# A change to a kernel

A Trainium2 kernel in Tile. Each change is traced through the code before it is run; then its result is given, and at the end why.

## The inputs

From the reference program:

~~~python
D_MODEL = 1024
BATCH = 1
SEQ = 2048
DEPTH = 2
HEAD_DIM = 64
ATTN_WIDTH = D_MODEL
N_Q_HEADS = ATTN_WIDTH // HEAD_DIM
N_KV_HEADS = N_Q_HEADS // 4
Q_PER_KV = N_Q_HEADS // N_KV_HEADS
KV_WIDTH = N_KV_HEADS * HEAD_DIM
WINDOW = 128
ATTN_BLOCK = 128
D_INNER = D_MODEL
SSM_HEAD_DIM = 64
N_SSM_HEADS = D_INNER // SSM_HEAD_DIM
N_SSM_GROUPS = 2
SSM_HEADS_PER_GROUP = N_SSM_HEADS // N_SSM_GROUPS
D_STATE = 128
CONV_WIDTH = 4
CHUNK = 128
CONV_CH = D_INNER + 2 * N_SSM_GROUPS * D_STATE
MIX_WIDTH = ATTN_WIDTH + D_INNER
IN_SPLITS = tuple(int(s) for s in np.cumsum([ATTN_WIDTH, KV_WIDTH, KV_WIDTH, ATTN_WIDTH, D_INNER, CONV_CH]))
IN_WIDTH = IN_SPLITS[-1] + N_SSM_HEADS
DEEPNORM_ALPHA = (2.0 * DEPTH) ** 0.25
DEEPNORM_BETA = (8.0 * DEPTH) ** -0.25
LN_EPS = 1e-5
RMS_EPS = 1e-5
kernel_name = "hybrid_swa_sink_ssd_deepnorm"
_drawn_inputs = setup_inputs
def setup_inputs(seed: int = 0) -> dict:
    key = jax.random.key(seed)
    ks = jax.random.split(key, 12)
    f32 = jnp.float32
    x = jax.random.normal(ks[0], (BATCH, SEQ, D_MODEL), f32)
    w_in = jax.random.normal(ks[1], (DEPTH, D_MODEL, IN_WIDTH), f32) * D_MODEL ** -0.5
    conv_w = jax.random.normal(ks[2], (DEPTH, CONV_WIDTH, CONV_CH), f32) * CONV_WIDTH ** -0.5
    conv_b = jax.random.normal(ks[3], (DEPTH, CONV_CH), f32) * 0.02
    dt0 = jnp.exp(jax.random.uniform(ks[4], (DEPTH, N_SSM_HEADS), f32) * (jnp.log(0.1) - jnp.log(0.001)) + jnp.log(0.001))
    dt_bias = dt0 + jnp.log(-jnp.expm1(-dt0))
    a_log = jnp.log(jax.random.uniform(ks[5], (DEPTH, N_SSM_HEADS), f32, 1.0, 16.0))
    d_skip = 1.0 + 0.1 * jax.random.normal(ks[6], (DEPTH, N_SSM_HEADS), f32)
    ssm_norm_w = 1.0 + 0.02 * jax.random.normal(ks[7], (DEPTH, D_INNER), f32)
    sinks = jax.random.normal(ks[8], (DEPTH, N_Q_HEADS), f32)
    w_out = jax.random.normal(ks[9], (DEPTH, MIX_WIDTH, D_MODEL), f32) * (MIX_WIDTH ** -0.5 * DEEPNORM_BETA)
    ln_g = 1.0 + 0.02 * jax.random.normal(ks[10], (DEPTH, D_MODEL), f32)
    ln_b = 0.02 * jax.random.normal(ks[11], (DEPTH, D_MODEL), f32)
    return {"x": x, "w_in": w_in, "conv_w": conv_w, "conv_b": conv_b, "dt_bias": dt_bias,
            "a_log": a_log, "d_skip": d_skip, "ssm_norm_w": ssm_norm_w, "sinks": sinks,
            "w_out": w_out, "ln_g": ln_g, "ln_b": ln_b}
def setup_inputs(seed=0):
    import zlib
    import numpy as np
    out = dict(_drawn_inputs(seed))
    spreads = {}
    factors = {'conv_b': 5.864, 'ssm_norm_w': 8.0, 'sinks': 67.087}
    for name, (base, spread) in spreads.items():
        noise = np.random.default_rng([zlib.crc32(name.encode()), seed]).standard_normal(out[name].shape)
        drawn = base * np.exp(spread * noise) if base else spread * noise
        out[name] = __import__('jax').numpy.asarray(drawn.astype(out[name].dtype))
    for name, factor in factors.items():
        out[name] = (out[name] * factor).astype(out[name].dtype)
    return out
~~~

## The kernel

This version passes the check below.

~~~python
from contextlib import ExitStack
import numpy as np
import concourse.bass as bass
import concourse.tile as tile
from concourse import mybir
from concourse.masks import make_identity
from concourse._compat import with_exitstack
F32 = mybir.dt.float32
F32R = mybir.dt.float32r
BF16 = mybir.dt.bfloat16
U8 = mybir.dt.uint8
AF = mybir.ActivationFunctionType
ALU = mybir.AluOpType
AX = mybir.AxisListType
P = 128
D = 1024
SEQ = 2048
DEPTH = 2
CH = 512
NCH = SEQ // CH
NB = CH // P
KT = D // P
ALPHA = (2.0 * DEPTH) ** 0.25
EPS = 1e-5
NEG = -1.0e30
WP = 512
GB = 1
@with_exitstack
def trunk(ctx, tc, a):
    nc = tc.nc
    PS = bass.MemoryType.PSUM
    const = ctx.enter_context(tc.tile_pool(name="const", bufs=1))
    lay = ctx.enter_context(tc.tile_pool(name="lay", bufs=2))
    xp = ctx.enter_context(tc.tile_pool(name="xp", bufs=1))
    wp = ctx.enter_context(tc.tile_pool(name="wp", bufs=3))
    ap_ = ctx.enter_context(tc.tile_pool(name="attn", bufs=2))
    sp = ctx.enter_context(tc.tile_pool(name="ssm", bufs=1))
    tp = ctx.enter_context(tc.tile_pool(name="tmp", bufs=2))
    sm = ctx.enter_context(tc.tile_pool(name="small", bufs=2))
    dram = ctx.enter_context(tc.tile_pool(name="dram", bufs=1, space=bass.MemoryType.DRAM))
    ps_acc = ctx.enter_context(tc.tile_pool(name="ps_acc", bufs=4, space=PS))
    ps_cm = ctx.enter_context(tc.tile_pool(name="ps_cm", bufs=2, space=PS))
    ps_mx = ctx.enter_context(tc.tile_pool(name="ps_mx", bufs=2, space=PS))
    def bank(pool, name):
        return pool.tile([P, 512], F32, name=name, tag="bank")
    h_dram = [dram.tile([CH, D], F32, name=f"h{c}") for c in range(NCH)]
    def w_load(src, n):
        t = wp.tile([P, WP], F32, name="wr")
        t = t[:, 0:n]
        nc.sync.dma_start(out=t if len(src.shape) == 2 else t.rearrange("p (k n) -> p k n", k=src.shape[1]), in_=src)
        return t
    ident = const.tile([P, P], F32, name="ident")
    make_identity(nc, ident)
    triu = const.tile([P, P], F32, name="triu")
    nc.sync.dma_start(out=triu, in_=a["triu"])
    triq = const.tile([P, P], F32, name="triq")
    nc.vector.tensor_scalar(out=triq, in0=triu, scalar1=0.25, scalar2=None, op0=ALU.mult)
    ones = const.tile([P, P], F32, name="ones")
    nc.vector.memset(ones, 1.0)
    low = const.tile([P, P], U8, name="low")
    nc.vector.tensor_copy(out=low, in_=w_load(a["low"], P))
    dh = const.tile([P, 16], F32, name="dh")
    nc.sync.dma_start(out=dh, in_=a["dh"])
    selc = const.tile([P, NB, P], F32R, name="selc")
    selc_f = w_load(a["selc"], 512)
    nc.vector.tensor_copy(out=selc, in_=selc_f.rearrange("p (c l) -> p c l", c=NB))
    zero = wp.tile([P, WP], F32, name="wr")[:, 0:192]
    nc.vector.memset(zero, 0.0)
    mhalf = const.tile([P, NB], F32, name="mhalf")
    nc.vector.memset(mhalf, -0.5)
    vw = []
    for i in range(3):
        pair = []
        for s in "hl":
            t = const.tile([P, 192], F32R, name=f"vw{s}{i}")
            nc.vector.tensor_copy(out=t, in_=zero)
            pair.append(t)
        vw.append(pair)
    kcar = [const.tile([P, 2, P], F32R, name=f"kc{i}") for i in range(4)]
    state = [const.tile([P, 512], F32, name=f"st{i}") for i in range(2)]
    halo = const.tile([P, 12, 3], F32, name="halo")
    cnt = {"w": 0, "vw": 0}
    def split(dst_h, dst_l, src, eng):
        if eng == "act":
            nc.scalar.copy(out=dst_h, in_=src)
        elif eng == "pool":
            nc.gpsimd.tensor_copy(out=dst_h, in_=src)
        else:
            nc.vector.tensor_copy(out=dst_h, in_=src)
        nc.vector.tensor_tensor(out=dst_l, in0=src, in1=dst_h.bitcast(F32), op=ALU.subtract)
    def w_split(dsrc, n, scale=None):
        src = w_load(dsrc, n)
        h = wp.tile([P, WP], F32R, name="wh")
        l = wp.tile([P, WP], F32R, name="wl")
        hs, ls = h[:, 0:n], l[:, 0:n]
        if scale is None:
            cnt["w"] += 1
            split(hs, ls, src, "act")
        else:
            nc.scalar.activation(out=hs, in_=src, func=AF.Copy, scale=scale)
            nc.vector.scalar_tensor_tensor(out=ls, in0=src, scalar=scale, in1=hs.bitcast(F32),
                                           op0=ALU.mult, op1=ALU.subtract)
        return hs, ls
    def layer_consts(L):
        c = {}
        t = lay.tile([P, 64], F32, name="rows")
        nc.sync.dma_start(out=t, in_=a["rows"][L])
        c["dtb"] = t[:, 0:16]
        c["aexp"] = lay.tile([P, 16], F32, name="aexp")
        nc.scalar.activation(out=c["aexp"], in_=t[:, 16:32], func=AF.Exp)
        c["dsk"] = lay.tile([P, 16], F32, name="dsk")
        nc.vector.tensor_scalar(out=c["dsk"], in0=t[:, 32:48], scalar1=0.5, scalar2=None, op0=ALU.mult)
        c["nsink"] = lay.tile([P, 16], F32, name="nsink")
        nc.vector.tensor_scalar(out=c["nsink"], in0=t[:, 48:64], scalar1=-1.0, scalar2=None, op0=ALU.mult)
        c["conv"] = lay.tile([P, 12, 5], F32, name="conv")
        nc.sync.dma_start(out=c["conv"], in_=a["conv"][L])
        c["nw"] = lay.tile([P, 8], F32, name="nw")
        nc.sync.dma_start(out=c["nw"], in_=a["nw"][L])
        return c
    def x_tiles():
        xh = [xp.tile([P, 4, CH], F32R, name=f"xh{i}") for i in range(2)]
        xl = [xp.tile([P, 4, CH], F32R, name=f"xl{i}") for i in range(2)]
        return xh, xl
    def stage_x(L, c):
        xh, xl = x_tiles()
        if L == 0:
            for k in range(KT):
                src = w_load(a["xT"][c][:, k, :], CH)
                split(xh[k // 4][:, k % 4, :], xl[k // 4][:, k % 4, :], src, "act")
        else:
            for b in range(NB):
                for kk in range(2):
                    r = w_load(h_dram[c][b * P:(b + 1) * P, kk * 512:(kk + 1) * 512], 512)
                    ps = bank(ps_mx, "ps_xt")
                    for k in range(4):
                        o = k * P
                        nc.tensor.transpose(out=ps[:, k * P:(k + 1) * P], in_=r[:, o:o + P], identity=ident)
                    pv = ps.rearrange("p (k t) -> p k t", k=4)
                    split(xh[kk][:, :, b * P:(b + 1) * P], xl[kk][:, :, b * P:(b + 1) * P], pv, "act")
        X = [(xh[k // 4][:, k % 4, :], xl[k // 4][:, k % 4, :]) for k in range(KT)]
        racc = []
        for b in range(NB):
            r = xp.tile([P, D], F32, name=f"racc{b}")
            src = a["xtok"][c * CH + b * P:c * CH + (b + 1) * P, :] if L == 0 else h_dram[c][b * P:(b + 1) * P, :]
            nc.sync.dma_start(out=r, in_=src)
            racc.append(r)
        return X, racc
    def proj_cm(X, wsrc, ps):
        for half in range(2):
            wh, wl = w_split(wsrc[:, half * 4:half * 4 + 4, :], 512)
            for kk in range(4):
                k = half * 4 + kk
                xh, xl = X[k]
                s = slice(kk * P, (kk + 1) * P)
                nc.tensor.matmul(out=ps, lhsT=wh[:, s], rhs=xh, start=(k == 0), stop=False)
                nc.tensor.matmul(out=ps, lhsT=wh[:, s], rhs=xl, start=False, stop=False)
                nc.tensor.matmul(out=ps, lhsT=wl[:, s], rhs=xh, start=False, stop=(k == KT - 1))
    def proj_tok(X, banks, k, wh, wl):
        for b in range(NB):
            xh, xl = X[k]
            s = slice(b * P, (b + 1) * P)
            nc.tensor.matmul(out=banks[b], lhsT=xh[:, s], rhs=wh, start=(k == 0), stop=False)
            nc.tensor.matmul(out=banks[b], lhsT=xh[:, s], rhs=wl, start=False, stop=False)
            nc.tensor.matmul(out=banks[b], lhsT=xl[:, s], rhs=wh, start=False, stop=(k == KT - 1))
    def stage_vdt(L, lc, X):
        banks = [bank(ps_acc, "ps_v") for _ in range(NB)]
        for k in range(KT):
            wh, wl = w_split(a["wvdt"][L][:, k, :], 272)
            proj_tok(X, [t[:, 0:272] for t in banks], k, wh, wl)
        vr = []
        dtr = sm.tile([P, NB, 16], F32, name="dtr", bufs=1)
        for b in range(NB):
            nc.vector.tensor_tensor(out=dtr[:, b, :], in0=banks[b][:, 256:272], in1=lc["dtb"], op=ALU.add)
            v = ap_.tile([P, 256], F32, name="vr", bufs=5)
            nc.scalar.copy(out=v, in_=banks[b][:, 0:256])
            vr.append(v)
        x = dtr.rearrange("p b h -> p (b h)")
        def t64(name):
            return sm.tile([P, 64], F32, name=name, bufs=1 if name[:2] in ("sp", "dt") and name not in ("dte", "dth") else 2)
        e, s, s2, q = t64("sp_e"), t64("sp_s"), t64("sp_s2"), t64("sp_q")
        nc.scalar.activation(out=e, in_=x, func=AF.Abs)
        nc.scalar.activation(out=e, in_=e, func=AF.Exp, scale=-1.0)
        nc.vector.tensor_scalar(out=s, in0=e, scalar1=2.0, scalar2=None, op0=ALU.add)
        nc.vector.reciprocal(out=s, in_=s)
        nc.vector.tensor_tensor(out=s, in0=s, in1=e, op=ALU.mult)
        nc.vector.tensor_tensor(out=s2, in0=s, in1=s, op=ALU.mult)
        nc.vector.tensor_scalar(out=q, in0=s2, scalar1=1.0 / 15, scalar2=None, op0=ALU.mult)
        for n in (13, 11, 9, 7, 5, 3):
            nc.vector.scalar_tensor_tensor(out=q, in0=q, scalar=1.0 / n, in1=s2, op0=ALU.add, op1=ALU.mult)
        nc.vector.scalar_tensor_tensor(out=q, in0=q, scalar=1.0, in1=s, op0=ALU.add, op1=ALU.mult)
        nc.vector.tensor_scalar(out=s, in0=x, scalar1=0.0, scalar2=None, op0=ALU.max)
        dt = t64("dt")
        nc.vector.scalar_tensor_tensor(out=dt, in0=q, scalar=2.0, in1=s, op0=ALU.mult, op1=ALU.add)
        da = sm.tile([P, 2, NB, 16], F32, name="da", bufs=1)
        nc.vector.scalar_tensor_tensor(out=da[:, 0], in0=dt.rearrange("p (b h) -> p b h", b=NB), scalar=-1.0,
                                       in1=lc["aexp"].unsqueeze(1).broadcast_to([P, NB, 16]),
                                       op0=ALU.mult, op1=ALU.mult)
        nc.vector.tensor_copy(out=da[:, 1], in_=da[:, 0])
        daf = da.rearrange("p u b h -> p (u b h)")
        ps = bank(ps_mx, "ps_da")
        nc.tensor.matmul(out=ps[:, 0:64], lhsT=triu, rhs=daf[:, 0:64], start=True, stop=True)
        nc.tensor.matmul(out=ps[:, 64:128], lhsT=ones, rhs=daf[:, 0:64], start=True, stop=True)
        nc.tensor.matmul(out=ps[:, 128:256], lhsT=daf, rhs=triu, start=True, stop=True)
        d = {}
        d["nacs"] = t64("nacs")
        nc.vector.tensor_scalar(out=d["nacs"], in0=ps[:, 0:64], scalar1=-1.0, scalar2=None, op0=ALU.mult)
        d["expA"] = t64("expA")
        nc.scalar.activation(out=d["expA"], in_=ps[:, 0:64], func=AF.Exp)
        nc.vector.tensor_scalar(out=d["expA"], in0=d["expA"], scalar1=0.5, scalar2=None, op0=ALU.mult)
        d["cdec"] = t64("cdec")
        nc.scalar.activation(out=d["cdec"], in_=ps[:, 64:128], func=AF.Exp)
        d["dte"] = t64("dte")
        nc.vector.tensor_tensor(out=d["dte"], in0=ps[:, 64:128], in1=d["nacs"], op=ALU.add)
        nc.scalar.activation(out=d["dte"], in_=d["dte"], func=AF.Exp)
        nc.vector.scalar_tensor_tensor(out=d["dte"], in0=d["dte"], scalar=0.25, in1=dt, op0=ALU.mult, op1=ALU.mult)
        d["dth"] = t64("dth")
        nc.vector.tensor_scalar(out=d["dth"], in0=dt, scalar1=0.5, scalar2=None, op0=ALU.mult)
        at = sm.tile([P, P], F32R, name="acsT")
        nc.vector.tensor_copy(out=at, in_=ps[:, 128:256])
        nc.vector.tensor_tensor(out=at[64:128], in0=ps[64:128, 128:256], in1=at.bitcast(F32)[64:128], op=ALU.subtract)
        d["acsT"] = at
        return vr, d
    def stage_k(L, c, pr, X):
        ps = bank(ps_cm, "ps_k")
        proj_cm(X, a["wcm"][L, pr], ps)
        kts = []
        for i in range(2):
            kv = 2 * pr + i
            kt = ap_.tile([P, 2, P + CH], F32R, name="kt", bufs=2)
            kf = kt.bitcast(F32)
            s, o = (slice(0, 64), slice(64, 128)) if i == 0 else (slice(64, 128), slice(0, 64))
            if c > 0:
                nc.gpsimd.tensor_copy(out=kt[:, :, 0:P], in_=kcar[kv].bitcast(F32))
            nc.scalar.copy(out=kt[s, 0, P:], in_=ps[s])
            nc.vector.tensor_tensor(out=kt[s, 1, P:], in0=ps[s], in1=kf[s, 0, P:], op=ALU.subtract)
            nc.scalar.copy(out=kt[o, 0, P:], in_=ps[s])
            nc.vector.tensor_copy(out=kt[o, 1, P:], in_=kf[s, 1, P:])
            nc.gpsimd.tensor_copy(out=kcar[kv], in_=kf[:, :, CH:CH + P])
            kts.append(kt)
        return kts
    def silu2(ps, name, pool, tag, bufs):
        th = tp.tile([P, 512], F32, name="th", bufs=1)
        nc.scalar.activation(out=th, in_=ps, func=AF.Tanh, scale=0.5)
        z = pool.tile([P, 512], F32, name=name, tag=tag, bufs=bufs)
        nc.vector.scalar_tensor_tensor(out=z, in0=th, scalar=1.0, in1=ps, op0=ALU.add, op1=ALU.mult)
        return z
    def proj_a(L, kv, X):
        qs, zs = [], []
        for j in range(2):
            ps = bank(ps_cm, "ps_q")
            proj_cm(X, a["wcm"][L, 2 + kv * 2 + j], ps)
            q = ap_.tile([P, 2, CH], F32R, name="q", bufs=3)
            qf = q.bitcast(F32)
            u, v = slice(0, 64), slice(64, 128)
            nc.scalar.activation(out=q[u, 0], in_=ps[u], func=AF.Copy, scale=0.125)
            nc.scalar.activation(out=q[v, 1], in_=ps[v], func=AF.Copy, scale=0.125)
            nc.vector.scalar_tensor_tensor(out=q[v, 0], in0=ps[u], scalar=0.125, in1=qf[u, 0],
                                           op0=ALU.mult, op1=ALU.subtract)
            nc.vector.scalar_tensor_tensor(out=q[u, 1], in0=ps[v], scalar=0.125, in1=qf[v, 1],
                                           op0=ALU.mult, op1=ALU.subtract)
            qs.append(q)
        for j in range(2):
            ps = bank(ps_cm, "ps_z")
            proj_cm(X, a["wcm"][L, 10 + kv * 2 + j], ps)
            zs.append(silu2(ps, "zsa", ap_, "zsa", 3))
        return qs, zs
    def v_window(v, kv):
        w = vw[cnt["vw"] % 3]
        cnt["vw"] += 1
        s = v[:, kv * 64:(kv + 1) * 64]
        nc.gpsimd.tensor_copy(out=w[0][:, 64:128], in_=s)
        nc.gpsimd.tensor_tensor(out=w[1][:, 64:128], in0=s, in1=w[0].bitcast(F32)[:, 64:128], op=ALU.subtract)
        return w
    def mix_a(L, lc, c, kv, vr, vprev, kt, qs, zs, mixt):
        bias = ap_.tile([P, 4, P], F32, name="bias", bufs=1)
        nc.sync.dma_start(out=bias, in_=a["bias"][kv])
        ns = lc["nsink"][:, kv * 4:kv * 4 + 4]
        wprev = v_window(vprev, kv) if c > 0 else None
        for b in range(NB):
            first = c == 0 and b == 0
            s4 = tp.tile([P, 4, P], F32, name="e4", bufs=3)
            if first:
                nc.gpsimd.memset(s4, NEG)
            blk = slice(b * P, (b + 1) * P)
            for j in range(2):
                ps = bank(ps_mx, "ps_s").rearrange("p (h u k) -> p h u k", h=2, u=2)
                for i in range(2):
                    if first:
                        ko, ks = ps[:, i, 1, :], slice(P, 2 * P)
                    else:
                        ko, ks = ps[:, i].rearrange("p u k -> p (u k)"), slice(b * P, b * P + 2 * P)
                    nc.tensor.matmul(out=ko, lhsT=qs[j][:, i, blk], rhs=kt[:, 0, ks], start=True, stop=False)
                    nc.tensor.matmul(out=ko, lhsT=qs[j][:, i, blk], rhs=kt[:, 1, ks], start=False, stop=True)
                sj = s4[:, 2 * j:2 * j + 2, :]
                if not first:
                    nc.scalar.copy(out=sj, in_=ps[:, :, 0, :])
                nc.vector.copy_predicated(out=sj, mask=low.unsqueeze(1).broadcast_to([P, 2, P]), data=ps[:, :, 1, :])
            m = sm.tile([P, 4], F32, name="m")
            for h in range(4):
                nc.vector.tensor_tensor_reduce(out=s4[:, h, :], in0=s4[:, h, :], in1=bias[:, h, :], scale=1.0,
                                               scalar=-3.0e38, op0=ALU.add, op1=ALU.max, accum_out=m[:, h:h + 1])
            nm = sm.tile([P, 4], F32, name="nm")
            nc.vector.scalar_tensor_tensor(out=nm, in0=m, scalar=-1.0, in1=ns, op0=ALU.mult, op1=ALU.min)
            es = sm.tile([P, 4], F32, name="es")
            nc.vector.tensor_tensor(out=es, in0=nm, in1=ns, op=ALU.subtract)
            nc.scalar.activation(out=es, in_=es, func=AF.Exp)
            den = sm.tile([P, 4], F32, name="den")
            for h in range(4):
                nc.scalar.activation(out=s4[:, h, :], in_=s4[:, h, :], func=AF.Exp, bias=nm[:, h:h + 1],
                                     accum_out=den[:, h:h + 1])
            nc.vector.tensor_tensor(out=den, in0=den, in1=es, op=ALU.add)
            nc.vector.reciprocal(out=den, in_=den)
            nc.vector.scalar_tensor_tensor(out=s4, in0=s4, scalar=0.5, in1=den.unsqueeze(2).broadcast_to([P, 4, P]),
                                           op0=ALU.mult, op1=ALU.mult)
            pt = bank(ps_mx, "ps_pt")
            for h in range(4):
                nc.tensor.transpose(out=pt[:, h * P:(h + 1) * P], in_=s4[:, h, :], identity=ident)
            ph = tp.tile([P, 4, P], F32R, name="fh")
            pl = tp.tile([P, 4, P], F32R, name="fl")
            split(ph, pl, pt.rearrange("p (h q) -> p h q", h=4), "act")
            wcur = v_window(vr[b], kv)
            terms = []
            if not first:
                gh = tp.tile([P, 4, P], F32R, name="gh", bufs=GB)
                gl = tp.tile([P, 4, P], F32R, name="gl", bufs=GB)
                for o, i in ((gh, ph), (gl, pl)):
                    nc.gpsimd.affine_select(out=o, in_=i.bitcast(F32), pattern=[[0, 4], [-1, P]],
                                            compare_op=ALU.is_ge, fill=0.0, base=-1, channel_multiplier=1)
                for i in (ph, pl):
                    nc.gpsimd.affine_select(out=i, in_=i.bitcast(F32), pattern=[[0, 4], [1, P]],
                                            compare_op=ALU.is_ge, fill=0.0, base=0, channel_multiplier=-1)
                terms += [(wprev[0], gh), (wprev[1], gh), (wprev[0], gl)]
            terms += [(wcur[0], ph), (wcur[1], ph), (wcur[0], pl)]
            po = bank(ps_mx, "ps_o")[:, 0:256].rearrange("p (j q) -> p j q", j=2)
            n = 0
            for w, pp in terms:
                for i in range(2):
                    nc.tensor.matmul(out=po, lhsT=w[:, 64 - 64 * i:192 - 64 * i],
                                     rhs=pp[:, i::2, :], start=(n == 0), stop=(n == 2 * len(terms) - 1))
                    n += 1
            t = tp.tile([P, 2, P], F32, name="yy")
            for j in range(2):
                nc.vector.tensor_tensor(out=t[:, j, :], in0=po[:, j, :], in1=zs[j][:, blk], op=ALU.mult)
            e0 = (kv % 2) * 2
            nc.scalar.copy(out=mixt[b][:, 0, e0:e0 + 2, :], in_=t)
            nc.vector.tensor_tensor(out=mixt[b][:, 1, e0:e0 + 2, :], in0=t,
                                    in1=mixt[b].bitcast(F32)[:, 0, e0:e0 + 2, :], op=ALU.subtract)
            wprev = wcur
    def new_mixt():
        return [xp.tile([P, 2, 4, P], F32R, name="mixt", bufs=4) for _ in range(NB)]
    def out_proj(L, grp, mixt, racc, evac, nw=None):
        for dh in range(2):
            banks = [bank(ps_acc, "ps_out") for _ in range(NB)]
            for e in range(4):
                wh, wl = w_split(a["wo"][L, grp, dh][:, e, :], 512, None if nw is None else nw[:, e:e + 1])
                for b in range(NB):
                    mh, ml = mixt[b][:, 0, e, :], mixt[b][:, 1, e, :]
                    nc.tensor.matmul(out=banks[b], lhsT=mh, rhs=wh, start=(e == 0), stop=False)
                    nc.tensor.matmul(out=banks[b], lhsT=mh, rhs=wl, start=False, stop=False)
                    nc.tensor.matmul(out=banks[b], lhsT=ml, rhs=wh, start=False, stop=(e == 3))
            for b in range(NB):
                evac(b, racc[b][:, dh * 512:(dh + 1) * 512], banks[b])
    def proj_s(L, lc, c, g, X, d):
        o = {}
        cl = {}
        xs_tok = sp.tile([P, NB, 512], F32, name="xs_tok")
        bt = [sp.tile([P, NB, P], F32R, name=f"bt{s}") for s in "hl"]
        for i in (4, 5, 0, 1, 2, 3):
            ti = g * 6 + i
            ps = bank(ps_cm, "ps_xbc")
            proj_cm(X, a["wcm"][L, 18 + ti], ps)
            raw = sp.tile([P, CH + 3], F32, name="craw", bufs=2)
            if c == 0:
                nc.gpsimd.memset(raw[:, 0:3], 0.0)
            else:
                nc.gpsimd.tensor_copy(out=raw[:, 0:3], in_=halo[:, ti, :])
            nc.scalar.copy(out=raw[:, 3:], in_=ps)
            nc.gpsimd.tensor_copy(out=halo[:, ti, :], in_=raw[:, CH:CH + 3])
            cw = lc["conv"][:, ti, :]
            acc = sp.tile([P, CH], F32, name="cacc", bufs=2)
            nc.scalar.activation(out=acc, in_=ps, func=AF.Identity, scale=cw[:, 3:4], bias=cw[:, 4:5])
            for j in range(3):
                nc.vector.scalar_tensor_tensor(out=acc, in0=raw[:, j:j + CH], scalar=cw[:, j:j + 1], in1=acc,
                                               op0=ALU.mult, op1=ALU.add)
            th = tp.tile([P, 512], F32, name="th", bufs=1)
            nc.scalar.activation(out=th, in_=acc, func=AF.Tanh, scale=0.5)
            nc.vector.scalar_tensor_tensor(out=acc, in0=th, scalar=1.0, in1=acc, op0=ALU.add, op1=ALU.mult)
            cl[i] = acc
            if i != 5:
                pt = bank(ps_mx, "ps_xt2")
                for b in range(NB):
                    nc.tensor.transpose(out=pt[:, b * P:(b + 1) * P], in_=acc[:, b * P:(b + 1) * P], identity=ident)
                pv = pt.rearrange("p (b n) -> p b n", b=NB)
                if i == 4:
                    split(bt[0], bt[1], pv, "act")
                else:
                    nc.scalar.copy(out=xs_tok[:, :, i * P:(i + 1) * P], in_=pv)
            else:
                ch_, cl_ = [sp.tile([P, CH], F32R, name=f"ct{s}") for s in "hl"]
                split(ch_, cl_, acc, "act")
                pc = bank(ps_mx, "ps_cb")
                for b in range(NB):
                    s = slice(b * P, (b + 1) * P)
                    nc.tensor.matmul(out=pc[:, s], lhsT=cl[4][:, s], rhs=acc[:, s], start=True, stop=True)
                cbm = sp.tile([P, NB, P], F32, name="cbm")
                nc.vector.tensor_tensor(out=cbm, in0=pc.rearrange("p (b l) -> p b l", b=NB),
                                        in1=triq.unsqueeze(1).broadcast_to([P, NB, P]), op=ALU.mult)
                o["cbm"] = cbm
                o["ct"] = (ch_, cl_)
        o["bt"] = bt
        o["xs"] = xs_tok
        banks = [bank(ps_acc, "ps_zs") for _ in range(NB)]
        for k in range(KT):
            wh, wl = w_split(a["wz"][L, g][:, k, :], 512)
            proj_tok(X, banks, k, wh, wl)
        o["zs"] = [silu2(banks[b], "zss", sp, "zss", 4) for b in range(NB)]
        return o
    def mix_s(L, lc, c, g, d, o, mixt):
        sel = [sp.tile([P, 4, P], F32R, name=f"sel{u}") for u in range(2)]
        for u in range(2):
            h0 = g * 8 + u * 4
            nc.gpsimd.tensor_tensor(out=sel[u], in0=d["acsT"].bitcast(F32).unsqueeze(1).broadcast_to([P, 4, P]),
                                    in1=dh[:, h0:h0 + 4].unsqueeze(2).broadcast_to([P, 4, P]), op=ALU.mult)
        ssq = sm.tile([P, NB], F32, name="ssq")
        for b in range(NB):
            blk = slice(b * P, (b + 1) * P)
            hs = slice(b * 16 + g * 8, b * 16 + g * 8 + 8)
            first = c == 0 and b == 0
            last = c == NCH - 1 and b == NB - 1
            xs = o["xs"][:, b, :].rearrange("p (h q) -> p h q", h=8)
            def bc(t):
                return t.unsqueeze(2).broadcast_to([P, 8, 64])
            xdt = tp.tile([P, 8, 64], F32, name="xx")
            nc.gpsimd.tensor_tensor(out=xdt, in0=xs, in1=bc(d["dth"][:, hs]), op=ALU.mult)
            yd = None
            es = []
            for u in range(2):
                pe = bank(ps_mx, "ps_e")
                nc.tensor.matmul(out=pe, lhsT=selc[:, b, :], rhs=sel[u], start=True, stop=True)
                e4 = tp.tile([P, 4, P], F32, name="e4", bufs=3)
                for h in range(4):
                    q = b * 16 + g * 8 + u * 4 + h
                    nc.vector.tensor_scalar(out=e4[:, h, :], in0=pe[:, h * P:(h + 1) * P],
                                            scalar1=d["nacs"][:, q:q + 1], scalar2=0.0, op0=ALU.add, op1=ALU.min)
                nc.scalar.activation(out=e4, in_=e4, func=AF.Exp)
                eng = nc.vector if u == 0 else nc.gpsimd
                eng.tensor_tensor(out=e4, in0=e4, in1=o["cbm"][:, b, :].unsqueeze(1).broadcast_to([P, 4, P]),
                                  op=ALU.mult)
                es.append(e4)
            yd = bank(ps_mx, "ps_yd")
            for h in range(8):
                nc.tensor.matmul(out=yd[:, h * 64:(h + 1) * 64], lhsT=es[h // 4][:, h % 4, :], rhs=xdt[:, h, :],
                                 start=True, stop=True)
            y = tp.tile([P, 512], F32, name="yy", bufs=2)
            yv = y.rearrange("p (h q) -> p h q", h=8)
            nc.gpsimd.tensor_tensor(out=yv, in0=xs, in1=bc(lc["dsk"][:, g * 8:g * 8 + 8]), op=ALU.mult)
            nc.vector.tensor_tensor(out=y, in0=y, in1=yd, op=ALU.add)
            if not first:
                sh = tp.tile([P, 512], F32R, name="gh", bufs=GB)
                sl = tp.tile([P, 512], F32R, name="gl", bufs=GB)
                split(sh, sl, state[g], "act")
                yo = bank(ps_mx, "ps_yo")
                ch_, cl_ = o["ct"]
                nc.tensor.matmul(out=yo, lhsT=ch_[:, blk], rhs=sh, start=True, stop=False)
                nc.tensor.matmul(out=yo, lhsT=ch_[:, blk], rhs=sl, start=False, stop=False)
                nc.tensor.matmul(out=yo, lhsT=cl_[:, blk], rhs=sh, start=False, stop=True)
                t1 = tp.tile([P, 8, 64], F32, name="xx")
                nc.vector.tensor_tensor(out=t1, in0=yo.rearrange("p (h q) -> p h q", h=8), in1=bc(d["expA"][:, hs]),
                                        op=ALU.mult)
                nc.gpsimd.tensor_tensor(out=yv, in0=yv, in1=t1, op=ALU.add)
            if not last:
                xd = tp.tile([P, 8, 64], F32, name="xx")
                nc.gpsimd.tensor_tensor(out=xd, in0=xs, in1=bc(d["dte"][:, hs]), op=ALU.mult)
                xh = tp.tile([P, 512], F32R, name="fh")
                xl = tp.tile([P, 512], F32R, name="fl")
                split(xh, xl, xd.rearrange("p h q -> p (h q)"), "act")
                stp = bank(ps_mx, "ps_st")
                bh, bl = o["bt"]
                nc.tensor.matmul(out=stp, lhsT=bh[:, b, :], rhs=xh, start=True, stop=False)
                nc.tensor.matmul(out=stp, lhsT=bh[:, b, :], rhs=xl, start=False, stop=False)
                nc.tensor.matmul(out=stp, lhsT=bl[:, b, :], rhs=xh, start=False, stop=True)
                sv = state[g].rearrange("p (h q) -> p h q", h=8)
                if first:
                    nc.vector.tensor_copy(out=state[g], in_=stp)
                else:
                    nc.gpsimd.tensor_tensor(out=sv, in0=sv, in1=bc(d["cdec"][:, hs]), op=ALU.mult)
                    nc.vector.tensor_tensor(out=state[g], in0=state[g], in1=stp, op=ALU.add)
            nc.gpsimd.tensor_tensor(out=y, in0=y, in1=o["zs"][b], op=ALU.mult)
            junk = tp.tile([P, 512], F32, name="th", bufs=1)
            nc.scalar.activation(out=junk, in_=y, func=AF.Square, accum_out=ssq[:, b:b + 1])
            pg = bank(ps_mx, "ps_g")
            for e in range(4):
                nc.tensor.transpose(out=pg[:, e * P:(e + 1) * P], in_=y[:, e * P:(e + 1) * P], identity=ident)
            split(mixt[b][:, 0], mixt[b][:, 1], pg.rearrange("p (e t) -> p e t", e=4), "act")
        rstd = sm.tile([P, NB], F32, name="rstd")
        nc.vector.tensor_scalar(out=rstd, in0=ssq, scalar1=1.0 / 2048, scalar2=EPS, op0=ALU.mult, op1=ALU.add)
        nc.gpsimd.tensor_tensor(out=rstd, in0=rstd, in1=mhalf, op=ALU.pow)
        nc.vector.tensor_scalar(out=rstd, in0=rstd, scalar1=0.5, scalar2=None, op0=ALU.mult)
        return rstd
    def norm_store(L, c, racc):
        for b in range(NB):
            r = racc[b]
            st = sm.tile([P, 2, 6], F32, name="bst")
            for i in range(2):
                nc.vector.bn_stats(out=st[:, i, :], in_=r[:, i * 512:(i + 1) * 512])
            mv = sm.tile([P, 2], F32, name="bmv")
            nc.vector.bn_aggr(out=mv, in_=st)
            rs = sm.tile([P, 1], F32, name="brs")
            nc.vector.tensor_scalar(out=rs, in0=mv[:, 1:2], scalar1=EPS, scalar2=None, op0=ALU.add)
            nc.gpsimd.tensor_tensor(out=rs, in0=rs, in1=mhalf[:, 0:1], op=ALU.pow)
            nc.vector.tensor_scalar(out=r, in0=r, scalar1=mv[:, 0:1], scalar2=rs, op0=ALU.subtract, op1=ALU.mult)
        for i in range(2):
            cs = slice(i * 512, (i + 1) * 512)
            gt = w_load(a["lng"][L][:, cs], 512)
            bt = w_load(a["lnb"][L][:, cs], 512)
            for b in range(NB):
                r = racc[b][:, cs]
                nc.gpsimd.tensor_tensor(out=r, in0=r, in1=gt, op=ALU.mult)
                nc.gpsimd.tensor_tensor(out=r, in0=r, in1=bt, op=ALU.add)
                if L == DEPTH - 1:
                    dst = a["out"][c * CH + b * P:c * CH + (b + 1) * P, cs]
                else:
                    dst = h_dram[c][b * P:(b + 1) * P, cs]
                nc.sync.dma_start(out=dst, in_=r)
    for L in range(DEPTH):
        lc = layer_consts(L)
        vprev = None
        for c in range(NCH):
            X, racc = stage_x(L, c)
            vr, d = stage_vdt(L, lc, X)
            for half in range(2):
                kts = stage_k(L, c, half, X)
                mixt = new_mixt()
                for i in range(2):
                    kv = half * 2 + i
                    qs, zs = proj_a(L, kv, X)
                    mix_a(L, lc, c, kv, vr, vprev, kts[i], qs, zs, mixt)
                def ev_a(b, r, ps, half=half):
                    if half == 0:
                        nc.vector.scalar_tensor_tensor(out=r, in0=r, scalar=ALPHA, in1=ps, op0=ALU.mult, op1=ALU.add)
                    else:
                        nc.vector.tensor_tensor(out=r, in0=r, in1=ps, op=ALU.add)
                out_proj(L, half, mixt, racc, ev_a)
                o = proj_s(L, lc, c, half, X, d)
                mixt = new_mixt()
                rstd = mix_s(L, lc, c, half, d, o, mixt)
                def ev_s(b, r, ps, rstd=rstd):
                    nc.vector.scalar_tensor_tensor(out=r, in0=ps, scalar=rstd[:, b:b + 1], in1=r,
                                                   op0=ALU.mult, op1=ALU.add)
                out_proj(L, 2 + half, mixt, racc, ev_s, lc["nw"][:, half * 4:half * 4 + 4])
            vprev = vr[NB - 1]
            norm_store(L, c, racc)
def _layout(x, w_in, conv_w, conv_b, dt_bias, a_log, d_skip, ssm_norm_w, sinks, w_out, ln_g, ln_b):
    f = np.float32
    x = np.asarray(x, f)[0]
    w_in = np.asarray(w_in, f)
    w_out = np.asarray(w_out, f)
    A = {}
    A["xT"] = x.T.reshape(KT, P, NCH, CH).transpose(2, 1, 0, 3)
    A["xtok"] = x
    cols = [1024 + 128 * i for i in range(2)] + [128 * i for i in range(8)] + [1536 + 128 * i for i in range(8)]
    for g in range(2):
        cols += [3584 + g * 512 + 128 * i for i in range(4)] + [4608 + g * 128, 4864 + g * 128]
    wk = w_in.reshape(DEPTH, KT, P, -1).transpose(0, 2, 1, 3)
    A["wcm"] = np.stack([wk[:, :, :, s:s + P] for s in cols], 1)
    A["wvdt"] = np.concatenate([wk[..., 1280:1536], wk[..., 5120:5136]], -1)
    A["wz"] = np.stack([wk[..., 2560 + g * 512:3072 + g * 512] for g in range(2)], 1)
    A["wo"] = w_out.reshape(DEPTH, 4, 4, P, 2, 512).transpose(0, 1, 4, 3, 2, 5)
    rows = np.concatenate([np.asarray(t, f) for t in (dt_bias, a_log, d_skip, sinks)], 1)
    A["rows"] = np.broadcast_to(rows[:, None, :], (DEPTH, P, 64))
    cv = np.concatenate([np.asarray(conv_w, f), np.asarray(conv_b, f)[:, None, :]], 1)
    order = []
    for g in range(2):
        order += [g * 512 + 128 * i for i in range(4)] + [1024 + g * 128, 1280 + g * 128]
    A["conv"] = np.stack([cv[:, :, s:s + P] for s in order], 1).transpose(0, 3, 1, 2)
    A["nw"] = np.asarray(ssm_norm_w, f).reshape(DEPTH, 8, P).transpose(0, 2, 1)
    A["lng"] = np.broadcast_to(np.asarray(ln_g, f)[:, None, :], (DEPTH, P, D))
    A["lnb"] = np.broadcast_to(np.asarray(ln_b, f)[:, None, :], (DEPTH, P, D))
    slopes = np.exp2(-8.0 * np.arange(1, 17, dtype=f) / 16).astype(f)
    i = np.arange(P)
    dist = ((i[:, None] - i[None, :]) % P).astype(f)
    A["bias"] = (-(slopes.reshape(4, 1, 4, 1) * dist[None, :, None, :])).astype(f)
    A["triu"] = (i[:, None] <= i[None, :]).astype(f)
    A["low"] = (i[None, :] <= i[:, None]).astype(f)
    r = np.arange(P)
    A["dh"] = (r[:, None] % 16 == np.arange(16)[None, :]).astype(f)
    A["selc"] = np.repeat(((r[:, None] % 64) // 16 == np.arange(4)[None, :]).astype(f), P, axis=1)
    return {k: np.ascontiguousarray(v) for k, v in A.items()}
def kernel(**inputs):
    import concourse.bacc as bacc
    from concourse.bass_utils import run_bass_kernel_spmd
    nc = bacc.Bacc("TRN2", target_bir_lowering=False, num_devices=1)
    arrays = _layout(**inputs)
    a = {n: nc.dram_tensor(n, v.shape, mybir.dt.from_np(v.dtype), kind="ExternalInput").ap()
         for n, v in arrays.items()}
    a["out"] = nc.dram_tensor("out", (SEQ, D), F32, kind="ExternalOutput").ap()
    with tile.TileContext(nc) as tc:
        trunk(tc, a)
    r = run_bass_kernel_spmd(nc, [arrays], core_ids=[0])
    return r.results[0]["out"].reshape(1, SEQ, D)
~~~

## The check

Each version is built for the chip and then run in the instruction-level simulator with its race detector on. The run must end, and the outputs must be finite and agree with the reference within bounds. A version can fail by a data race, a semaphore race, a deadlock, NaN or inf, wrong values, a read of memory that it has not written, or a refusal by the build. The simulator fills memory that was never written with NaN and refuses most reads of bytes that still belong to an earlier tile. Tile gives a tile its slot at its first write; tiles of one tag take their slots in the order in which the code first writes them, while other ready work may be reordered; a deadlock over slots is found when the kernel is built. The race detector takes semaphore waits and drains, with what follows from them, as order. Queue order serves between TensorE's matmuls and transposes, except in the row-tile case below; on another engine it does not order a compute instruction's write after an earlier compute instruction's read, whatever the distance. It also counts as data races, when nothing orders them, two engines on one PSUM bank and 32-partition quadrant, reads included; two matmuls from different row tiles of one tiling mode into one bank and quadrant; and two Pool instructions in which different Q7 cores both read or both write the same 16 partitions, the cores being counted from each operand's start partition. A wait on an engine's compute instruction covers its earlier compute instructions. Most reads of SBUF or PSUM bytes last written under another tensor's name are refused, padding included.

## Change 1, to the kernel above

~~~diff
--- before.py
+++ after.py
@@ -25,6 +25,8 @@
 NEG = -1.0e30
 WP = 512
 GB = 1
+CB = 4
+PJ = 3
 @with_exitstack
 def trunk(ctx, tc, a):
     nc = tc.nc
@@ -38,9 +40,9 @@
     tp = ctx.enter_context(tc.tile_pool(name="tmp", bufs=2))
     sm = ctx.enter_context(tc.tile_pool(name="small", bufs=2))
     dram = ctx.enter_context(tc.tile_pool(name="dram", bufs=1, space=bass.MemoryType.DRAM))
-    ps_acc = ctx.enter_context(tc.tile_pool(name="ps_acc", bufs=4, space=PS))
-    ps_cm = ctx.enter_context(tc.tile_pool(name="ps_cm", bufs=2, space=PS))
-    ps_mx = ctx.enter_context(tc.tile_pool(name="ps_mx", bufs=2, space=PS))
+    ps_pj = ctx.enter_context(tc.tile_pool(name="ps_pj", bufs=PJ, space=PS))
+    ps_mx = ctx.enter_context(tc.tile_pool(name="ps_mx", bufs=8 - PJ, space=PS))
+    ps_acc = ps_cm = ps_pj
     def bank(pool, name):
         return pool.tile([P, 512], F32, name=name, tag="bank")
     h_dram = [dram.tile([CH, D], F32, name=f"h{c}") for c in range(NCH)]
@@ -131,20 +133,22 @@
             for b in range(NB):
                 for kk in range(2):
                     r = w_load(h_dram[c][b * P:(b + 1) * P, kk * 512:(kk + 1) * 512], 512)
-                    ps = bank(ps_mx, "ps_xt")
+                    ps = bank(ps_pj, "ps_xt")
                     for k in range(4):
                         o = k * P
                         nc.tensor.transpose(out=ps[:, k * P:(k + 1) * P], in_=r[:, o:o + P], identity=ident)
                     pv = ps.rearrange("p (k t) -> p k t", k=4)
                     split(xh[kk][:, :, b * P:(b + 1) * P], xl[kk][:, :, b * P:(b + 1) * P], pv, "act")
         X = [(xh[k // 4][:, k % 4, :], xl[k // 4][:, k % 4, :]) for k in range(KT)]
+        return X
+    def load_res(L, c):
         racc = []
         for b in range(NB):
             r = xp.tile([P, D], F32, name=f"racc{b}")
             src = a["xtok"][c * CH + b * P:c * CH + (b + 1) * P, :] if L == 0 else h_dram[c][b * P:(b + 1) * P, :]
             nc.sync.dma_start(out=r, in_=src)
             racc.append(r)
-        return X, racc
+        return racc
     def proj_cm(X, wsrc, ps):
         for half in range(2):
             wh, wl = w_split(wsrc[:, half * 4:half * 4 + 4, :], 512)
@@ -369,25 +373,23 @@
             ti = g * 6 + i
             ps = bank(ps_cm, "ps_xbc")
             proj_cm(X, a["wcm"][L, 18 + ti], ps)
-            raw = sp.tile([P, CH + 3], F32, name="craw", bufs=2)
-            if c == 0:
-                nc.gpsimd.memset(raw[:, 0:3], 0.0)
-            else:
-                nc.gpsimd.tensor_copy(out=raw[:, 0:3], in_=halo[:, ti, :])
-            nc.scalar.copy(out=raw[:, 3:], in_=ps)
-            nc.gpsimd.tensor_copy(out=halo[:, ti, :], in_=raw[:, CH:CH + 3])
             cw = lc["conv"][:, ti, :]
-            acc = sp.tile([P, CH], F32, name="cacc", bufs=2)
+            acc = sp.tile([P, CH], F32, name="cacc", bufs=CB)
             nc.scalar.activation(out=acc, in_=ps, func=AF.Identity, scale=cw[:, 3:4], bias=cw[:, 4:5])
-            for j in range(3):
-                nc.vector.scalar_tensor_tensor(out=acc, in0=raw[:, j:j + CH], scalar=cw[:, j:j + 1], in1=acc,
-                                               op0=ALU.mult, op1=ALU.add)
+            for j in range(2, -1, -1):
+                m = 3 - j
+                nc.vector.scalar_tensor_tensor(out=acc[:, m:], in0=ps[:, 0:CH - m], scalar=cw[:, j:j + 1],
+                                               in1=acc[:, m:], op0=ALU.mult, op1=ALU.add)
+                if c > 0:
+                    nc.vector.scalar_tensor_tensor(out=acc[:, 0:m], in0=halo[:, ti, j:3], scalar=cw[:, j:j + 1],
+                                                   in1=acc[:, 0:m], op0=ALU.mult, op1=ALU.add)
+            nc.scalar.copy(out=halo[:, ti, :], in_=ps[:, CH - 3:CH])
             th = tp.tile([P, 512], F32, name="th", bufs=1)
             nc.scalar.activation(out=th, in_=acc, func=AF.Tanh, scale=0.5)
             nc.vector.scalar_tensor_tensor(out=acc, in0=th, scalar=1.0, in1=acc, op0=ALU.add, op1=ALU.mult)
             cl[i] = acc
             if i != 5:
-                pt = bank(ps_mx, "ps_xt2")
+                pt = bank(ps_pj, "ps_xt2")
                 for b in range(NB):
                     nc.tensor.transpose(out=pt[:, b * P:(b + 1) * P], in_=acc[:, b * P:(b + 1) * P], identity=ident)
                 pv = pt.rearrange("p (b n) -> p b n", b=NB)
@@ -398,7 +400,7 @@
             else:
                 ch_, cl_ = [sp.tile([P, CH], F32R, name=f"ct{s}") for s in "hl"]
                 split(ch_, cl_, acc, "act")
-                pc = bank(ps_mx, "ps_cb")
+                pc = bank(ps_pj, "ps_cb")
                 for b in range(NB):
                     s = slice(b * P, (b + 1) * P)
                     nc.tensor.matmul(out=pc[:, s], lhsT=cl[4][:, s], rhs=acc[:, s], start=True, stop=True)
@@ -522,34 +524,46 @@
                 else:
                     dst = h_dram[c][b * P:(b + 1) * P, cs]
                 nc.sync.dma_start(out=dst, in_=r)
+    def ev_alpha(b, r, ps):
+        nc.vector.scalar_tensor_tensor(out=r, in0=r, scalar=ALPHA, in1=ps, op0=ALU.mult, op1=ALU.add)
+    def ev_add(b, r, ps):
+        nc.vector.tensor_tensor(out=r, in0=r, in1=ps, op=ALU.add)
+    def ev_rstd(rstd):
+        def ev(b, r, ps):
+            nc.vector.scalar_tensor_tensor(out=r, in0=ps, scalar=rstd[:, b:b + 1], in1=r, op0=ALU.mult, op1=ALU.add)
+        return ev
+    late = []
+    def flush():
+        while late:
+            late.pop(0)()
     for L in range(DEPTH):
         lc = layer_consts(L)
         vprev = None
         for c in range(NCH):
-            X, racc = stage_x(L, c)
+            X = stage_x(L, c)
             vr, d = stage_vdt(L, lc, X)
             for half in range(2):
                 kts = stage_k(L, c, half, X)
+                qs, zs = proj_a(L, half * 2, X)
+                flush()
+                if half == 0:
+                    racc = load_res(L, c)
                 mixt = new_mixt()
-                for i in range(2):
-                    kv = half * 2 + i
-                    qs, zs = proj_a(L, kv, X)
-                    mix_a(L, lc, c, kv, vr, vprev, kts[i], qs, zs, mixt)
-                def ev_a(b, r, ps, half=half):
-                    if half == 0:
-                        nc.vector.scalar_tensor_tensor(out=r, in0=r, scalar=ALPHA, in1=ps, op0=ALU.mult, op1=ALU.add)
-                    else:
-                        nc.vector.tensor_tensor(out=r, in0=r, in1=ps, op=ALU.add)
-                out_proj(L, half, mixt, racc, ev_a)
+                mix_a(L, lc, c, half * 2, vr, vprev, kts[0], qs, zs, mixt)
+                qs, zs = proj_a(L, half * 2 + 1, X)
+                mix_a(L, lc, c, half * 2 + 1, vr, vprev, kts[1], qs, zs, mixt)
                 o = proj_s(L, lc, c, half, X, d)
+                out_proj(L, half, mixt, racc, ev_alpha if half == 0 else ev_add)
                 mixt = new_mixt()
                 rstd = mix_s(L, lc, c, half, d, o, mixt)
-                def ev_s(b, r, ps, rstd=rstd):
-                    nc.vector.scalar_tensor_tensor(out=r, in0=ps, scalar=rstd[:, b:b + 1], in1=r,
-                                                   op0=ALU.mult, op1=ALU.add)
-                out_proj(L, 2 + half, mixt, racc, ev_s, lc["nw"][:, half * 4:half * 4 + 4])
+                def tail(L=L, c=c, half=half, mixt=mixt, racc=racc, rstd=rstd, lc=lc):
+                    out_proj(L, 2 + half, mixt, racc, ev_rstd(rstd), lc["nw"][:, half * 4:half * 4 + 4])
+                    if half == 1:
+                        norm_store(L, c, racc)
+                late.append(tail)
             vprev = vr[NB - 1]
-            norm_store(L, c, racc)
+        if L == DEPTH - 1:
+            flush()
 def _layout(x, w_in, conv_w, conv_b, dt_bias, a_log, d_skip, ssm_norm_w, sinks, w_out, ln_g, ln_b):
     f = np.float32
     x = np.asarray(x, f)[0]
@@ -598,3 +612,4 @@
         trunk(tc, a)
     r = run_bass_kernel_spmd(nc, [arrays], core_ids=[0])
     return r.results[0]["out"].reshape(1, SEQ, D)
+TCKW={'schedule_with_timeline_sim':False}
~~~

### Trace

1. The hunks, in order.
 - Constants: adds `CB = 4` and `PJ = 3`.
 - Pools: `ps_acc` (4), `ps_cm` (2) and `ps_mx` (2) become `ps_pj` with 3 bufs and `ps_mx` with 5; `ps_acc = ps_cm = ps_pj`.
 - `stage_x`: `ps_xt` moves to `ps_pj`; the residual load is split off as `load_res`.
 - `proj_s`: `craw` is dropped; the conv taps read `ps` and `halo`; `cacc` has `CB` slots; `halo` is written by ScalarE from `ps`.
 - `ps_xt2` and `ps_cb` move to `ps_pj`.
 - Main loop: new evacuation helpers, a `late` list of deferred tails, `out_proj` of attention moved after `proj_s`, and a final flush.
 - A module-level `TCKW` dictionary that no printed line reads.

2. PSUM total. `bank` makes `[P, 512]` F32 tiles, 2048 bytes per partition, one bank each. `bufs=PJ` gives 3 and `bufs=8 - PJ` gives 5, so 8 banks of 8. Space closes. Every tile made by `bank` carries `tag="bank"`, so all tiles from `ps_pj` share three slots, whatever their names.

3. `stage_x` at L=0, c=0. This path takes `w_load` and `split` only, with no PSUM tile. `zero`, `low` and the constants are as before. It returns `X` only, and the caller takes `X = stage_x(L, c)`, so the return shape agrees. Nothing holds a `ps_pj` slot when `stage_vdt` begins.

4. `stage_vdt`, the first user of `ps_pj`. `banks = [bank(ps_acc, "ps_v") for _ in range(NB)]` with `NB = CH // P = 512 // 128 = 4`. Four tiles of one tag are thus asked from three slots. Does a group of four need to be live at once? The loop is `for k in range(KT)` outside and `for b in range(NB)` inside `proj_tok`, so each bank accumulates over k=0..7, with `start=(k == 0)` and `stop=(k == KT - 1)`.
 - k=0, b=0: `banks[0]` takes slot 0.
 - k=0, b=1: `banks[1]` takes slot 1.
 - k=0, b=2: `banks[2]` takes slot 2.
 - k=0, b=3: `banks[3]` needs a fourth slot and must wait for the release of `banks[0]`, `banks[1]` or `banks[2]`.

5. When is `banks[0]` released? Its last readers are `nc.vector.tensor_tensor(out=dtr[:, b, :], in0=banks[b][:, 256:272], ...)` and `nc.scalar.copy(out=v, in_=banks[b][:, 0:256])`, which need the k=7 matmul into it. The same holds for `banks[1]` and `banks[2]`. So `banks[3]` can begin only after one of the other three has gone through all eight k.

6. Can reordering save this? Later work that is ready may be taken ahead, so the k=1 matmuls into `banks[0]` could overtake the blocked k=0 matmul into `banks[3]`. That would need the weights of k=1..7 while those of k=0 are still held for `banks[3]`. In `w_split`, `h = wp.tile([P, WP], F32R, name="wh")` and `l` named `wl` come from `wp`, with `bufs=3`.
 - k=0 takes `wh` slot 0, k=1 slot 1, k=2 slot 2.
 - k=3 needs slot 0, whose tile still has readers outstanding: `nc.tensor.matmul(out=banks[b], lhsT=xh[:, s], rhs=wh, ...)` at k=0 with b=3.
 - The k=1 and k=2 weights are likewise held by b=3.
 So `banks[0]` gets at most k=0, 1, 2 and stops before k=3.

7. The cycle, written out: first write of `banks[3]` → release of one of `banks[0..2]` → its k=7 matmul → `wh` of k=3 → release of `wh` of k=0 → k=0 matmul into `banks[3]` → first write of `banks[3]`. Every edge is a data or slot dependency, so no order of ready work breaks it. It is met at L=0, c=0, before `stage_k`.

8. Could the pool be larger than it looks? `bank` passes no `bufs`, and `PJ` is assigned once, to 3. `ps_acc` is rebound to `ps_pj` and `stage_vdt` reads it as a closure after that binding. In the version before, `ps_acc` had 4 bufs, exactly `NB`. The count of four live tiles against three slots stands.

9. Other sites with the same demand. `out_proj` takes `banks = [bank(ps_acc, "ps_out") for _ in range(NB)]` with e=0..3 outside: e=3 needs the `wh` slot held by e=0 for `banks[3]`, the same cycle. `proj_s` takes four `ps_zs` banks with k=0..7 outside, the same again. `proj_cm` users hold one bank each and would fit.

10. Conv rewrite. `acc` starts with tap 3 and bias over all 512 columns. For j=2, m=1: `acc[:, 1:]` gets `ps[:, 0:511]`, and `acc[:, 0:1]` gets `halo[:, ti, 2:3]`, the previous column. For j=0, m=3: `acc[:, 3:]` gets `ps[:, 0:509]`, and `acc[:, 0:3]` gets `halo[:, ti, 0:3]`. The shifts are right; at c=0 the skipped head stands for zeros. `halo` is written from `ps[:, 509:512]` after its reads at c>0, and at c=0 it is written before any read. Each VectorE instruction has one PSUM tensor input (`ps`) and one SBUF input (`acc`), which is within the limit the Trainium skill's PSUM page gives. This closes.

11. `cacc` lifetime. Order 4, 5, 0, 1, 2, 3: `cl[4]` is last read by `ps_cb` in iteration 5. Four slots suffice. If an `ps_xbc` bank is still live, `ps_xt2` or `ps_cb` is a second `ps_pj` tile, so two of three; no cycle there.

12. Deferred tails. `tail` binds `mixt`, `racc`, `rstd` and `lc` as defaults, so late binding is not a fault. `flush()` in half 0 runs before `racc = load_res(L, c)`, so the old `racc` tiles are finished before new ones are written. In half 1 the flush finishes half 0's tail before `new_mixt()`.

13. Layer change. The last tail of L=0 would run in L=1, c=0, after `stage_x(1, 0)`. That stage reads `h_dram[0]`, stored by the c=0 tail flushed during c=1, so the data is written first. `h_dram[3]` is stored at the flush in L=1, c=0 and read at c=3. The tail's `lc` tiles stay within `lay`'s two bufs. This closes.

14. Ranking. The conv rewrite, the halo and the deferred tails close. The four accumulators of `stage_vdt` on three `ps_pj` slots, with `wh`/`wl` three deep, form a cycle on every schedule, in the first chunk. A deadlock over slots is found at the build, before any value is computed. The forecast is a deadlock.

Verdict before the run: it deadlocks (chance of passing: 3 in 100).

### Result

The version deadlocked.

~~~text
DeadlockException: Deadlock detected!
Tile ps_v_186 (needed by I-202, InstMatmult from kernel.py::166) is waiting for a slot of tag 'bank' of pool 'ps_pj' (bufs=3); all of that tag's slots are held by ps_v_183, ps_v_184, ps_v_185.
Tile bias_1042 (needed by I-1043, InstDMACopy from kernel.py::280) is waiting for a slot of tag 'bias' (without tag= or offset=, a tile's tag is its name) of pool 'attn' (bufs=1); all of that tag's slots are held by bias_615.
Tile racc0_4868 (needed by I-4869, InstDMACopy from kernel.py::149) is waiting for a slot of tag 'racc0' (without tag= or offset=, a tile's tag is its name) of pool 'xp' (bufs=1); all of that tag's slots are held by racc0_603.
Tile racc1_4870 (needed by I-4871, InstDMACopy from kernel.py::149) is waiting for a slot of tag 'racc1' (without tag= or offset=, a tile's tag is its name) of pool 'xp' (bufs=1); all of that tag's slots are held by racc1_605.
Tile racc2_4872 (needed by I-4873, InstDMACopy from kernel.py::149) is waiting for a slot of tag 'racc2' (without tag= or offset=, a tile's tag is its name) of pool 'xp' (bufs=1); all of that tag's slots are held by racc2_607.
Tile racc3_4874 (needed by I-4875, InstDMACopy from kernel.py::149) is waiting for a slot of tag 'racc3' (without tag= or offset=, a tile's tag is its name) of pool 'xp' (bufs=1); all of that tag's slots are held by racc3_609.
Tile wh_243 (needed by I-245, InstTensorCopy from kernel.py::87) is waiting for a slot of tag 'wh' (without tag= or offset=, a tile's tag is its name) of pool 'wp' (bufs=3); all of that tag's slots are held by wh_189, wh_207, wh_225.
Tile wr_295 (needed by I-296, InstDMACopy from kernel.py::52) is waiting for a slot of tag 'wr' (without tag= or offset=, a tile's tag is its name) of pool 'wp' (bufs=3); all of that tag's slots are held by wr_241, wr_259, wr_277.
If the tiles on a line above must be live at the same time, raise bufs= for their tag or give some of them another tag.
[cut]
~~~

## Trying a fix

Steps 4 to 7 found this fault: ps_v_186 is banks[3], the holders ps_v_183 to ps_v_185 are banks[0..2], and wh_243 is the k=3 weight behind wh_189, wh_207 and wh_225. The repair must supply four `ps_pj` slots; `PJ` also serves the `ps_out` and `ps_zs` sites of step 9.

~~~diff
--- before.py
+++ after.py
@@ -27,5 +27,5 @@
 GB = 1
 CB = 4
-PJ = 3
+PJ = 4
 @with_exitstack
 def trunk(ctx, tc, a):
~~~

Four slots admit every group of `NB` accumulators, so the k=0 weights are released. `ps_mx` falls to 8 - 4 = 4, still above its former two, and PSUM stays at eight banks. In code order no other tag needs more live tiles than it has slots: the conv path holds one bank at a time, and `flush()` ends the deferred `racc` and `mixt` uses before new writes. The remaining risk is a fault in the conv rewrite or deferred tails that the deadlock hid. Chance of passing: 92 in 100.

The patched version passed the check.

The run confirms that four `ps_pj` slots end the deadlock and that the conv rewrite and deferred tails pass together in the simulator; neither was tested alone, and the patched version was not run on a chip. The patch cures the fault by supplying the missing slot, and adds no explicit dependency. The word "must" before the patch is too strict: a separate `ps_acc` with four slots, as before the change, would also hold each group of four. It gives up one of the change's five `ps_mx` slots, so a tile there may have to wait for a release that five slots would not have required. `out_proj` and `proj_s` draw on the same `PJ`, so no other place needs mending.

## Why change 1 failed

The rule comes from the code's counts and the message: accumulators that a loop keeps open together need a slot each, when too few weight slots let any of them finish first. Here four tiles cannot share three slots. Before the change, `ps_acc` had `bufs=4`, exactly `NB`, and served only such groups, while `ps_cm` had its own two.

On a chip. The build stops while the instructions are being ordered, so no program exists and nothing reaches a chip.

The trace in hindsight. Steps 4 to 7 decided it, and the message matches them.

Step 10 is false in "Each VectorE instruction has one PSUM tensor input (`ps`)": the instructions with `in0=halo[:, ti, j:3]` read two SBUF tensors and no PSUM. The input limit still holds.

The result settles that running the ready k=1 and k=2 work ahead does not break the ring. Step 9's cycles in `out_proj` and `proj_s` lie behind the first and were not run with three slots; in the patched version `PJ = 4` covers their four banks. The failing run stopped at the build, so it computed no value of the conv rewrite or the deferred tails. The patched version keeps their lines unchanged and passed with them.

To carry over. When PSUM pools are merged under one tag, compare its slot count with the most accumulators that one loop keeps open at once, then check whether the weight slots let any of them finish without the blocked one.
